# A change to a kernel

A Trainium2 kernel in raw Bass. Each change is traced through the code before it is run; then its result is given, and at the end why.

## The inputs

From the reference program:

~~~python
D_MODEL = 1024
BATCH = 1
SEQ = 1024
DEPTH = 2
DEC_BATCH = 8
DEC_SEQ = 8
PAST_LEN = 512
PAGE_SIZE = 128
N_A_LAYERS = DEPTH // 2
N_B_LAYERS = DEPTH - N_A_LAYERS
D_RNN = (D_MODEL * 5) // 4
RG_BLOCKS = 16
RG_BLOCK_W = D_RNN // RG_BLOCKS
RG_CONV_W = 4
RG_C = 8.0
N_HEADS = 16
HEAD_DIM = 64
Q_BLOCK = 128
D_FF = 3 * D_MODEL
FFN_CONV_W = 3
EPS = 1e-6
kernel_name = 'yoco_rglru_fox_convffn_step'
~~~

The reference program's inputs, by name, type and shape:

~~~text
x_prompt: float32 [1, 1024, 1024]
x_sample: float32 [8, 8, 1024]
c_prompt: float32 [1, 1024]
c_sample: float32 [8, 1024]
cache_k: float32 [40, 128, 16, 64]
cache_v: float32 [40, 128, 16, 64]
cache_logf: float32 [40, 128, 16]
page_table: int32 [8, 4]
state_rglru_conv: float32 [1, 8, 3, 1280]
state_rglru_h: float32 [1, 8, 1280]
state_ffn_conv: float32 [2, 8, 2, 6144]
mod_w: float32 [2, 1024, 6144]
mod_b: float32 [2, 6144]
norm_mix_g: float32 [2, 1024]
norm_ffn_g: float32 [2, 1024]
rg_w_in: float32 [1, 1024, 2560]
rg_conv_w: float32 [1, 4, 1280]
rg_conv_b: float32 [1, 1280]
rg_wa: float32 [1, 16, 80, 80]
rg_ba: float32 [1, 1280]
rg_wx: float32 [1, 16, 80, 80]
rg_bx: float32 [1, 1280]
rg_lambda: float32 [1, 1280]
rg_w_out: float32 [1, 1280, 1024]
kv_norm_g: float32 [1024]
kv_mod_w: float32 [1024, 2048]
kv_mod_b: float32 [2048]
kv_w: float32 [1024, 2064]
kv_b_f: float32 [16]
fa_wq: float32 [1, 1024, 1024]
fa_wo: float32 [1, 1024, 1024]
ffn_w_up: float32 [2, 1024, 6144]
ffn_conv_w: float32 [2, 3, 6144]
ffn_conv_b: float32 [2, 6144]
ffn_w_down: float32 [2, 3072, 1024]
final_norm_g: float32 [1024]
~~~

## The kernel

This version passes the check below. Parts that the changes do not touch are left out, as marked.

~~~python
from contextlib import ExitStack, contextmanager
import concourse.bass as bass
from concourse import mybir
ALU = mybir.AluOpType
ACT = mybir.ActivationFunctionType
F32 = mybir.dt.float32
F32R = mybir.dt.float32r
BF16 = mybir.dt.bfloat16
AX_X = mybir.AxisListType.X
P = 128
D = 1024
KT = D // P
SEQ = 1024
NB, TD = 8, 8
TS = NB * TD
PAD = 2
S0 = SEQ + PAD
T = S0 + TS
PC = S0 // 3
TC = SEQ + TS
# ... lines 21 to 25 left out
FT = D_FF // P
GC = 4
# ... lines 28 to 31 left out
EPS = 1e-6
# ... lines 33 to 56 left out
NORMS = [(mod_at(0, SH1), mod_at(0, SC1)), (mod_at(0, SH2), mod_at(0, SC2)), (KV_SH, KV_SC),
         (mod_at(1, SH1), mod_at(1, SC1)), (mod_at(1, SH2), mod_at(1, SC2)), None]
# ... lines 59 to 76 left out
XW = 4
# ... lines 78 to 87 left out
        done = min(MOD_SLICES, done + (4 if kind == "r" else BURST))
    return done
# ... lines 90 to 95 stand in the diff
    return min(QUARTER * j, T - QUARTER)
U_RG, U_OUT, U_FFN, U_LF, U_D = 2 * RT, 2 * KT, 2 * FT + NG * GC, 2, KT
UNITS_1 = U_RG + U_OUT + U_FFN + U_LF + 3 * U_D
UNITS_2 = U_D + U_FFN
# ... lines 100 to 105 stand in the diff
    def next(self, k=1):
        self.n += k
        return self.n + self.loop
    def now(self):
        return self.n + self.loop
@contextmanager
def rounds(eng, trips, per):
    before = [(c, c.n, c.loop) for c in per]
    with eng.Fori(0, trips) as i:
        for c, k in per.items():
            c.loop = c.loop + i * k
        yield i
    for c, n, loop in before:
        assert c.n - n == per[c], (c.sem, c.n - n, per[c])
        c.n, c.loop = n + per[c] * trips, loop
def trunk(nc, I, O):
# ... lines 122 to 124 left out
    def at(name, off, shape, dt=F32):
        size = 4 if dt != BF16 else 2
        for s in shape[1:]:
            size *= s
        placed.append(off + size)
        assert off + size <= 212832, (name, off + size)
        return nc.alloc_sbuf_tensor_at(name, shape, dt, offset=B0 + off, align_bytes=4)
# ... lines 132 to 139 left out
    TB = T * 4
    O_X, O_HN, O_R3, O_W, O_C = 0, KT * TB, 3 * KT * TB, 3 * KT * TB + 65408, 3 * KT * TB + 65408 + 6 * UNIT * 4
# ... lines 142 to 147 stand in the diff
    WL = w("WL", [P, 2, UNIT], F32R)
    c = Area(O_C, 212832)
    MOD = c("MOD", [P, MT, NV])
    MODB = c("MODB", [P, MT])
    NGAIN = c("NGAIN", [P, 6, KT])
    RS_OFF = c.off
    RS = c("RS", [P, T])
    ID = c("ID", [P, P])
    ONES = c("ONES", [P, P])
    IDB = c("IDB", [P, P], BF16)
    MSKB = c("MSKB", [P, P], BF16)
    RGP = c("RGP", [P, RT, 8])
    SP4 = c("SP4", [P, RT])
    SPT = c("SPT", [P, 4, RT])
    H0 = c("H0", [P, RT, NB])
    KVB = c("KVB", [NH, 1])
    CT = c("CT", [P, KT, NV])
    SG = c("SG", [P, KT, NV])
# ... lines 166 to 171 stand in the diff
    CQ_OFF = c.off
    CQ = c("CQ", [P, KT, NH])
    HST = at("HST", CQ_OFF, [P, RT, NV])
    EA = c("EA", [P, P])
    BM = c("BM", [P, NB])
    MQ = c("MQ", [P, TD])
# ... lines 178 to 182 left out
    CUM_OFF = c.off
    CUM = c("CUM", [NH, SEQ])
    TNS = at("TNS", CUM_OFF, [P, KT, TS])
    CUMM = at("CUMM", CUM_OFF, [P, PAST + TS])
    CUMS = at("CUMS", RS_OFF, [P, PAST + TS])
    MKS = at("MKS", RS_OFF + 4 * (PAST + TS), [P, NB, TS])
    n_ = Area(O_R3, O_W)
    TN = n_("TN", [P, 2, T])
    n_.off = O_R3 + 2 * TB
    SV = n_("SV", [P, 4, QUARTER])
    assert n_.off <= O_R3 + 16384
    n_.off = O_R3 + 2 * GC * TB
    SQ = n_("SQ", [P, 2, T])
    ACC = n_("ACC", [P, T])
    MU = [at(f"MU{n}", O_R3 + (16384 + 4096 * n if n < 4 else 48000 + 4096 * (n - 4)), [P, 2, 512]) for n in range(8)]
    CTP = at("CTP", CUM_OFF + 2048, [P, KT, 32])
# ... lines 199 to 227 left out
    WF = 2 + S0 + NB * (2 + TD)
    FU = f("FU", [P, 2, WF])
    FC = f("FC", [P, 2, T])
    FHALO = f("FHALO", [P, 2 * FT, NB * 2])
    FST = f("FST", [P, 2 * FT, 2 * NV])
    FCW = f("FCW", [P, 2 * FT, 4])
# ... lines 234 to 246 left out
    TQ = kv("TQ", [P, 2, T])
# ... lines 248 to 274 left out
    VB = [a(f"VB{n}", [P, NPG, D]) for n in range(2)]
    OS = a("OS", [P, 2 * P])
# ... lines 277 to 279 left out
    EAK = [w2(f"EAK{e}", [P, P]) for e in range(2)]
    EAP = w2("EAP", [P, P])
    KN = w2("KN", [P, KT, TS])
    VST = w2("VST", [P, KT, TS])
# ... lines 284 to 287 left out
    VN = b("VN", [TS, D])
    SS = [b(f"SS{e}", [P, KEYS]) for e in range(2)]
    PTS = at("PTS", CUM_OFF, [P, NPG + 1, P])
    LFP = CUMM[:, 0:PAST]
    OH = at("OH", O_HN, [P, KT, T], F32R)
    OL = at("OL", O_R3, [P, KT, T], F32R)
    KSC = nc.dram_tensor("k_split", [NH, 2, HD, SEQ], F32, kind="Internal").ap()
# ... lines 295 to 297 left out
    NCS = nc.dram_tensor("logs", [NH, 2, SEQ], F32, kind="Internal").ap()
# ... lines 299 to 306 stand in the diff
        const_rows kq_in0 kq_in1 kq_in2 kq_in3 x_kept x_again v_in0 v_in1 s_ready max_done exp_done inv_done p_normed turned0 turned1 pt_act pt_dve weighed
# ... lines 308 to 310 left out
    S = {n: ctx.enter_context(nc.semaphore(n)) for n in names}
# ... lines 312 to 317 left out
    def req(ap):
        return ap.rearrange("p (b t) -> p b t", b=NB)
    def three(ap):
        return ap.rearrange("p (b x) -> p b x", b=3)
    def prompt(slot, rows=P):
        return three(PS[0:rows, SLOT[slot]:SLOT[slot] + 1536])[:, :, 0:PC]
    def sample(slot, rows=P):
        o = SLOT[slot] + 1024 + SEQ - 2 * PC
        return PS[0:rows, o:o + TS]
    def two(ap):
        return ap.rearrange("p (b x) -> p b x", b=2)
    def two_banks(slot):
# ... lines 330 to 335 stand in the diff
        def weights(first, units, peel, left_out=0):
            k = 0
            if peel:
                for u in range(2):
                    sp.dma_start(WRAW[:, u, :], I["wstream"][u]).then_inc(S[f"w_raw{u}"], 16)
                k = 1
            with sp.Fori(k, units // 2) as i:
# ... lines 343 to 351 stand in the diff
        def first_slice(x):
            if x > 7:
                sp.wait_ge(S["mods_used"], x - 7)
# ... lines 355 to 430 left out
        def keys(k):
            for g, page in enumerate(pages[k]):
                sp.dma_start(KB[k % 3][:, g, :, :], I["cache_k"][page]).then_inc(S[f"kb_in{k % 3}"], 16)
# ... lines 434 to 472 left out
    def _(pool):
# ... lines 474 to 477 left out
        raw, hi = [Count(S["w_raw0"]), Count(S["w_raw1"])], Count(S["pool_hi"])
# ... lines 479 to 495 left out
        def attention():
            for g in range(GROUPS):
                for a, qt in enumerate(TILE_QT[g % 2]):
                    for e in range(2):
# ... lines 500 to 502 left out
                        L = (qt + 1) * P
# ... lines 504 to 520 left out
    def _(pe):
        split = Count(S["split_done"])
        free = [Count(S["free0"]), Count(S["free1"])]
        ready = [S["ready0"], S["ready1"]]
        acc, hn, hh = Count(S["dve_acc"], 2), Count(S["dve_lo"], 1), Count(S["act_hi"])
# ... lines 526 to 531 stand in the diff
            for n, k in enumerate(kts):
                if fresh:
                    pe.wait_ge(fresh.sem, fresh.next())
# ... lines 535 to 541 left out
        def unit_job(u, xh, xl, fresh=None):
            pe.wait_ge(split.sem, split.next())
            pe.wait_ge(free[u].sem, free[u].next())
            job(u, tiles(WH, u), tiles(WL, u), xh, xl, range(KT), fresh=fresh).then_inc(ready[u], 1)
        def two_units(roots_in_psum=True, between=None):
# ... lines 547 to 576 left out
            for k, units in [(k, (0, 1)) for k in range(2, SHARED)] + [(k, (u,)) for u in range(2) for k in range(SHARED, KT)]:
# ... lines 578 to 583 left out
                if units[0] == 0:
                    pe.wait_ge(hn.sem, hn.next())
                for u in units:
# ... lines 587 to 592 stand in the diff
                unit_job(1, xh, xl)
                pairs -= 1
            with rounds(pe, pairs, {split: 2, free[0]: 1, free[1]: 1}):
                for u in range(2):
                    unit_job(u, xh, xl)
        def sums():
# ... lines 599 to 604 left out
            for u in range(2):
                pe.wait_ge(sq.sem, sq.next(1 if u else KT - 1))
                for j in range(4):
                    mm = pe.matmul(PS[32 * j:32 * j + 32, 0:QUARTER], ONES[:, 0:32],
                                   SQ[:, u, quarter(j):quarter(j) + QUARTER], start=False, stop=True, skip_group_check=True)
            mm.then_inc(ready[0], 1)
        def spread():
            pe.wait_ge(rows_done.sem, rows_done.next())
# ... lines 613 to 618 stand in the diff
        def mod_product(x, buf, sem, landed):
# ... lines 620 to 623 left out
                pe.wait_ge(S["mods_tile"], c - 1)
# ... lines 625 to 682 left out
        def out_pair(fresh=None):
            for u in range(2):
                for s in range(2):
                    if u == 0:
                        pe.wait_ge(free[s].sem, free[s].next())
                    pe.wait_ge(split.sem, split.next())
                    job(s, tiles(WH, s), tiles(WL, s), YH, YL, range(RH * u, RH * u + RH), u == 0, u == 1,
                        fresh if s == 0 else None).then_inc(ready[s] if u else S["used_pe"], 1)
# ... lines 691 to 699 stand in the diff
                    pe.wait_ge(act_chunk.sem, chunks)
                    for u in range(2):
                        pe.wait_ge(split.sem, split.next())
# ... lines 703 to 707 left out
            def last_down():
                chunks = act_chunk.next(GC)
                for v in range(4):
# ... lines 711 to 714 left out
                    for part in (range(GC - 1), range(GC - 1, GC)):
                        for s in range(2):
# ... lines 717 to 720 left out
                            at_ = (s * GC + part[0]) * P
                            mm = job(s, lambda n: WH[:, u, at_ + n * P:at_ + (n + 1) * P],
                                     lambda n: WL[:, u, at_ + n * P:at_ + (n + 1) * P], AH, AL, part,
# ... lines 724 to 741 stand in the diff
            for x in (HH, HL):
                for j in range(4):
                    mm = pe.matmul(PS[32 * j:32 * j + NH, 0:LOGQ], LFW[:, k, :],
# ... lines 745 to 751 stand in the diff
            v_kept.next()
            if not first:
                pe.wait_ge(v_kept.sem, v_kept.now())
# ... lines 755 to 759 left out
        turn_values(0, first=True)
# ... lines 761 to 765 left out
        two_units(roots_in_psum=False, between=lambda: turn_values(1))
# ... lines 767 to 898 left out
        turn_back(NB - 1)
# ... lines 900 to 907 stand in the diff
        ready, free = [Count(S["ready0"]), Count(S["ready1"])], [S["free0"], S["free1"]]
        sq_free, x_done, var, tn = Count(S["dve_acc"]), Count(S["x_done"]), Count(S["dve_var"]), Count(S["dve_tn"])
        spread = Count(S["rs_psum"])
        me = Count(S["act_self"])
# ... lines 912 to 915 left out
        def chain(ins):
            ins.then_inc(me.sem, 1)
            act.wait_ge(me.sem, me.next())
        def got(s):
            act.wait_ge(ready[s].sem, ready[s].next())
            act.sem_inc(S["used_act"], 1)
        def squares(made=None):
            with rounds(act, KT // 2, {sq_free: 2} | ({made: 2} if made else {})) as i:
                for u in range(2):
                    if made:
# ... lines 926 to 933 stand in the diff
        def kept(j):
            act.wait_ge(spread.sem, spread.next())
            a, b = QUARTER * j, min(QUARTER * j + QUARTER, T)
# ... lines 937 to 939 left out
        def high(n, tiles=range(KT)):
            for k in tiles:
                sh = NORMS[n][0] + k
                if k == 0 and n != 3:
                    kept(0)
                    for j in range(4):
                        if j < 3:
                            kept(j + 1)
                        act.wait_ge(tn.sem, tn.next())
                        a, b = QUARTER * j, min(QUARTER * j + QUARTER, SEQ)
                        ins = act.activation(HH[:, 0, a:b], TN[:, 0, a:b], ACT.Identity, bias=MOD[:, sh, 0:1])
                        if j in (1, 2):
                            ins.then_inc(S["hi_part"], 1)
                else:
                    act.wait_ge(tn.sem, tn.next())
                    ins = act.activation(HH[:, k, 0:SEQ], (TQ if n == 3 else TN)[:, k % 2, 0:SEQ], ACT.Identity,
                                         bias=MOD[:, sh, 0:1])
                ins.then_inc(S["act_hi"], 1)
                if k == 1:
                    act.wait_ge(S["dve_tns"], n + 1)
                    act.activation(HH[:, :, SEQ:TC], TNS[:], ACT.Copy).then_inc(S["act_his"], 1)
        def norm(n, sums=True):
# ... lines 962 to 974 stand in the diff
        conv_free, pair_free, tanh_ = Count(S["conv_free"]), Count(S["pair_free"]), Count(S["act_tanh"])
        for jt in range(2):
            act.dma_start(GW[:, jt], I["rg_gate_w"][jt]).then_inc(S[f"gate_w{jt}"], 16)
# ... lines 978 to 1034 left out
        for s in range(2):
            ready[s].next(KT // 2)
        act_rdy = Count(S["act_ready"])
# ... lines 1038 to 1054 stand in the diff
                act.activation(AH[:, c, 0:TC], FC[:, 0, 0:TC], ACT.Copy).then_inc(S["f_hi"], 1)
            def down():
                for s in range(2):
# ... lines 1058 to 1068 stand in the diff
                with rounds(act, GC - 1, ones) as c:
# ... lines 1070 to 1081 stand in the diff
        v_turned, v_kept = Count(S["v_turned"]), Count(S["v_kept"])
        def staged(s, where):
# ... lines 1084 to 1088 left out
        def halves_out(s, to, i):
            act.wait_ge(free[s], ready[s].now() + 1)
            for half in range(2):
                src = (SLO if half else SHI)
# ... lines 1093 to 1108 stand in the diff
        chain(act.activation(LE[:], LA[:], ACT.Exp, scale=-1.0))
        act.activation(LE[:], LE[:], ACT.Ln, bias=ONES[0:NH, 0:1]).then_inc(S["lf_e"], 1)
        act.wait_ge(S["lf_ready"], 1)
        act.dma_start(O["lf"], LF[:]).then_inc(S["lf_out"], 16)
# ... lines 1113 to 1121 stand in the diff
            act.wait_ge(v_turned.sem, v_turned.next())
            act.wait_ge(vout[u].sem, vout[u].next(16))
# ... lines 1124 to 1240 left out
        heads_back(NB - 1)
# ... lines 1242 to 1248 stand in the diff
            kept(j)
# ... lines 1250 to 1254 left out
    def _(dve):
        ready, free = [Count(S["ready0"]), Count(S["ready1"])], [S["free0"], S["free1"]]
        sq, root, hi = Count(S["act_sq"]), Count(S["act_root"]), Count(S["act_hi"])
        roots = Count(S["rs_root"])
        accs, los = Count(S["dve_acc"], 2), Count(S["dve_lo"], 1)
        me = Count(S["dve_self"])
        TT, TSC, STT = dve.tensor_tensor, dve.tensor_scalar, dve.scalar_tensor_tensor
        def chain(ins):
            ins.then_inc(me.sem, 1)
            dve.wait_ge(me.sem, me.next())
        def got(s):
            dve.wait_ge(ready[s].sem, ready[s].next())
        def add_square(u):
# ... lines 1268 to 1280 stand in the diff
            chain(TT(z, z, v, ALU.mult))
            STT(y, z, 1.5, y, ALU.add, ALU.mult).then_inc(S["rs_rows"], 1)
        def first_scaled(n):
            for j in range(4):
                a, b = QUARTER * j, min(QUARTER * j + QUARTER, SEQ)
                dve.wait_ge(root.sem, root.next())
                STT(TN[:, 0, a:b], X[:, 0, a:b], MOD[:, NORMS[n][1], 0:1], RS[:, a:b], ALU.mult, ALU.mult)\
                    .then_inc(S["dve_tn"], 1)
# ... lines 1289 to 1295 stand in the diff
            chain(TT(TNS[:], X[:, :, S0:T], RS[:, S0:T].unsqueeze(1).broadcast_to([P, KT, TS]), ALU.mult))
            t = TNS[:].rearrange("p k (b t) -> p k b t", b=NB)
            by, plus = (MOD[:, c:c + KT, 1:NV].unsqueeze(3).broadcast_to([P, KT, NB, TD]) for c in (sc, sh))
            chain(TT(t, t, by, ALU.mult))
            TT(t, t, plus, ALU.add).then_inc(S["dve_tns"], 1)
# ... lines 1301 to 1308 stand in the diff
            los.next()
        def norm(n, sums=True):
            if sums:
                rms()
            if n != 3:
                first_scaled(n)
            else:
                scaled(n, 0)
            scaled(n, 1)
# ... lines 1318 to 1323 stand in the diff
        def residual(s, k, gate, per_unit=1):
            got(s)
# ... lines 1326 to 1334 left out
        dve.sem_inc(S["dve_acc"], 2)
        dve.sem_inc(S["dve_lo"], 1)
# ... lines 1337 to 1365 stand in the diff
        chain(dve.memset(ACC[:], 0.0))
# ... lines 1367 to 1369 left out
            dve.tensor_copy(MROW[:], PS[:, o:o + STRIP]).then_inc(S["mods_row"], 1)
# ... lines 1371 to 1376 left out
              .then_inc(S["mods_tile"], 1)
# ... lines 1378 to 1382 left out
        dve.sem_inc(free[1], 1)
# ... lines 1384 to 1392 stand in the diff
        chain(gained(0))
        norm(0, sums=False)
        def all_mods():
            dve.wait_ge(S["mods_tile"], CHUNKS)
# ... lines 1397 to 1480 left out
        def residuals(gate, per_unit=1):
# ... lines 1482 to 1499 stand in the diff
        xdone = Count(S["x_done"])
        dve.wait_ge(xdone.sem, xdone.next(KT))
# ... lines 1502 to 1508 stand in the diff
            def taps(n):
# ... lines 1510 to 1538 left out
            with rounds(dve, NG - 1, {ready[0]: 8, ready[1]: 8, me: GC * 5 + KT,
# ... lines 1540 to 1543 left out
                with rounds(dve, GC - 1, ones) as c:
# ... lines 1545 to 1554 stand in the diff
            for j in range(4):
# ... lines 1556 to 1570 left out
        k_hi = Count(S["k_hi"])
        def keys_low(s):
            got(s)
            dve.wait_ge(k_hi.sem, k_hi.next(2))
            TT(SLO[:, s, 0:2 * PC].rearrange("p (b x) -> p b x", b=2), prompt(s)[:, 0:2, :],
               SHI[:, s, 0:2 * PC].rearrange("p (b x) -> p b x", b=2).bitcast(F32), ALU.subtract)
            TT(SLO[:, s, 2 * PC:SEQ], prompt(s)[:, 2, 0:SEQ - 2 * PC], SHI[:, s, 2 * PC:SEQ].bitcast(F32),
               ALU.subtract).then_inc(free[s], 1)
        def queries_low(s):
# ... lines 1580 to 1582 left out
            STT(SLO[:, s, 0:2 * PC].rearrange("p (b x) -> p b x", b=2), prompt(s)[:, 0:2, :], c,
# ... lines 1584 to 1594 stand in the diff
            ready[s].next(KT // 2)
        dve.wait_ge(S["lf_out"], 16)
        dve.wait_ge(S["cum_out"], 32)
        norm(3, sums=False)
# ... lines 1599 to 1714 left out
N_CONSTS = 11
# ... lines 1716 to 1735 left out
    def ffn(l):
        up, dn = a["ffn_w_up"][l], a["ffn_w_down"][l]
        def pair(n):
            return [unit(cols(up, P * n, P * n + P)), unit(cols(up, D_FF + P * n, D_FF + P * n + P))]
        def down(g):
            r0 = g * GC * P
            return [unit(*(cols(dn, P * o, P * o + P, r0, r0 + GC * P) for o in (2 * v, 2 * v + 1))) for v in range(4)]
        out = []
        for g in range(NG):
            out += pair(GC * g)
            if g:
                out += down(g - 1)
            for c in range(1, GC):
                out += pair(GC * g + c)
        return out + down(NG - 1)
# ... lines 1751 to 1771 left out
    par = np.stack([chan(v) for v in (*a["rg_conv_w"][0], a["rg_conv_b"][0], a["rg_ba"][0], a["rg_bx"][0],
                                      a["rg_lambda"][0])], 2)
# ... lines 1774 to 1812 left out
    arrays, ins, outs = {}, {}, {}
    for name, v in _layouts(inputs).items():
        arrays[f"in_{name}"] = np.ascontiguousarray(v)
        ins[name] = nc.dram_tensor(f"in_{name}", v.shape, mybir.dt.from_np(v.dtype), kind="ExternalInput").ap()
# ... lines 1817 to 1832 left out
~~~

## The check

Each version is built for the chip and then run in the instruction-level simulator with its race detector on. The run must end, and the outputs must be finite and agree with the reference within bounds. A version can fail by a data race, a semaphore race, a deadlock, NaN or inf, wrong values, a read of memory that it has not written, or a refusal by the build. The simulator fills memory that was never written with NaN and refuses most reads of bytes that still belong to an earlier tile.

## Change 1, to the kernel above

~~~diff
--- before.py
+++ after.py
@@ -90,6 +90,12 @@
 def chunk_ended(item):
     a, b = (slices_done(x) // KT for x in (item, item + 1))
     return 2 + a if b > a else None
+RAW_HI = {1: (0, 1, 2, 3, 4, 10, 11, 12), 2: tuple(range(KT)), 4: tuple(range(KT, 2 * KT))}
+RAW_LO = {1: (8, 9, 5, 6, 7, 13, 14, 15), 2: tuple(range(KT, 2 * KT)), 4: tuple(range(KT))}
+RAW_ORDER = (1, 2, 4)
+ROOT_ORDER = (3, 0, 1, 2)
+def raw_needed(n, k):
+    return max(r for r in range(KT) for t in (RAW_HI[n][r], RAW_LO[n][r]) if t in (k, KT + k)) + 1
 QUARTER = 273
 ROOT_AT = (0, 1536, 2048, 2560)
 def quarter(j):
@@ -100,6 +106,7 @@
 SHARED = 5
 PIECES = ((0, PC), (PC, 2 * PC), (2 * PC, TC))
 LOGQ = TC // 4
+RAW_PIECES = ((0, PC), (PC, 2 * PC), (2 * PC, SEQ))
 class Count:
     def __init__(self, sem, n=0):
         self.sem, self.n, self.loop = sem, n, 0
@@ -142,6 +149,7 @@
     X = at("X", O_X, [P, KT, T])
     HH = at("HH", O_HN, [P, KT, T], F32R)
     HL = at("HL", O_HN + KT * TB, [P, KT, T], F32R)
+    HN = at("HN", O_HN, [P, 2 * KT, T], F32R)
     w = Area(O_W, O_C)
     WRAW = w("WRAW", [P, 2, UNIT])
     WH = w("WH", [P, 2, UNIT], F32R)
@@ -166,6 +174,7 @@
     ZERO = c("ZERO", [P, 1])
     WARM = c("WARM", [P, 1])
     TINY = c("TINY", [P, 1])
+    SHC = c("SHC", [P, 2])
     NM = c("NM", [P, 4])
     SUM = c("SUM", [P, 4])
     RI = c("RI", [P, 4])
@@ -299,8 +308,9 @@
     PS = ctx.enter_context(nc.psum_tensor("PS", [P, 8 * 512], F32))
     SLOT = (0, 1536)
     names = """w_raw0 w_raw1 pool_hi split_done used_pe used_act used_dve ready0 ready1 free0 free1
-        mu0 mu1 mu2 mu3 mu4 mu5 mu6 mu7 ms0 ms1 ms2 ms3 ms4 ms5 mods_used consts filled sigmoid silu mods_row mods_turned mods_tile mods_done lam_exp sp_done x_in
+        mu0 mu1 mu2 mu3 mu4 mu5 mu6 mu7 ms0 ms1 ms2 ms3 ms4 ms5 mods_used c_in consts filled sigmoid silu mods_row mods_turned mods_tile mods_done lam_exp sp_done x_in
         act_sq dve_acc dve_var rs_root rs_rows rs_psum act_root hi_part act_his act_hi dve_tn dve_tns dve_lo act_self dve_self
+        raw_hi raw_lo raw_main raw_scaled raw_shift raw_used raw_smp sums_done
         rg_halo gate_w0 gate_w1 conv_free xc_ready act_tanh act_sqrt pair_free late_done hn_free
         y_hi y_ready x_done x_back rst_out ffn_in ffn_out f_conv f_gelu f_prod f_hi act_ready
         kv_out0 kv_out1 k_hi split_out0 split_out1 v_staged v_turned v_kept v_out0 v_out1 lf_w lf_logits lf_e lf_ready lf_out cum_out q_ready
@@ -330,6 +340,8 @@
         return two(PS[:, SLOT[slot]:SLOT[slot] + 1024])[:, :, 0:PC]
     def third_bank(slot):
         return PS[:, SLOT[slot] + 1024:SLOT[slot] + 1024 + TC - 2 * PC]
+    def third_prompt(slot):
+        return PS[:, SLOT[slot] + 1024:SLOT[slot] + 1024 + SEQ - 2 * PC]
     block = ctx.enter_context(nc.Block())
     @block.sync
     def _(sp):
@@ -343,9 +355,7 @@
                 for u in range(2):
                     sp.wait_ge(S["split_done"], first + i * 2 + u - 1 - left_out)
                     sp.dma_start(WRAW[:, u, :], I["wstream"][i * 2 + first + u]).then_inc(S[f"w_raw{u}"], 16)
-        for dst, src in ((CT, "cT"), (MODB, "mod_b"), (NGAIN, "gains"), (ID, "ident"), (CQ, "mask"),
-                         (RGP, "rg_par"), (H0, "rg_h0"), (KVB, "kv_b"), (EA, "pick_head"), (BM, "req_rows"), (MQ, "pick_q")):
-            sp.dma_start(dst[:], I[src]).then_inc(S["consts"], 16)
+        sp.dma_start(CT[:], I["cT"]).then_inc(S["c_in"], 16)
         def mod_slice(x):
             c, k = x // KT, x % KT
             return I["mod_w"].rearrange("(c i h) p k x -> c h p k i x", i=2, h=2)[c, k // 4][:, k % 4]
@@ -526,6 +536,8 @@
         sq, rows_done = Count(S["act_sq"]), Count(S["rs_rows"])
         part, his = Count(S["hi_part"]), Count(S["act_his"])
         act_chunk = Count(S["act_ready"], 1)
+        raw_hi, raw_lo, kept = Count(S["raw_hi"]), Count(S["raw_lo"]), Count(S["act_root"])
+        samples_in = Count(S["raw_smp"])
         def tiles(t, u):
             return lambda n: t[:, u, n * P:(n + 1) * P]
         def job(slot, wh, wl, xh, xl, kts, first=True, last=True, fresh=None):
@@ -587,6 +599,78 @@
                     mm = part_of(k, u, (0, 1, 2), True)
                     if k == KT - 1:
                         mm.then_inc(ready[u], 1)
+        def raw_units(n):
+            def part(u, k, w_, x, tiles_of, first, last):
+                for c, (lo, hi) in enumerate(RAW_PIECES):
+                    o = SLOT[u] + 512 * c
+                    mm = pe.matmul(PS[:, o:o + hi - lo], w_[:, u, k * P:(k + 1) * P], HN[:, tiles_of[n][k], lo:hi],
+                                   start=first, stop=last)
+                return mm
+            def high(u, k):
+                part(u, k, WH, HN, RAW_HI, k == 0, False)
+                part(u, k, WL, HN, RAW_HI, False, False)
+            def low(u, k):
+                return part(u, k, WH, HN, RAW_LO, False, k == KT - 1)
+            def samples_and_shift(u):
+                o = SLOT[u] + 1024 + SEQ - 2 * PC
+                for k in range(KT):
+                    for w_, x in ((WH, HH), (WL, HH), (WH, HL)):
+                        mm = pe.matmul(PS[:, o:o + T - SEQ], w_[:, u, k * P:(k + 1) * P], x[:, k, SEQ:T], start=False,
+                                       stop=k == KT - 1 and x is HL, skip_group_check=True)
+                mm.then_inc(S["raw_shift"], 1)
+            def square_sums():
+                pe.wait_ge(acc.sem, acc.next(KT - 2))
+                acc.next(2)
+                for j in range(4):
+                    pe.matmul(PS[32 * j:32 * j + 32, 3072:3072 + QUARTER], ONES[:, 0:32],
+                              ACC[:, quarter(j):quarter(j) + QUARTER], start=True, stop=True, skip_group_check=True)
+                for u in range(2):
+                    pe.wait_ge(sq.sem, sq.next(1 if u else KT - 1))
+                    for j in range(4):
+                        mm = pe.matmul(PS[32 * j:32 * j + 32, 3072:3072 + QUARTER], ONES[:, 0:32],
+                                       SQ[:, u, quarter(j):quarter(j) + QUARTER], start=False, stop=True,
+                                       skip_group_check=True)
+                mm.then_inc(S["sums_done"], 1)
+            def spread_two(half):
+                if half:
+                    pe.wait_ge(kept.sem, kept.next(2))
+                    kept.next(2)
+                else:
+                    pe.wait_ge(rows_done.sem, rows_done.next())
+                for i in range(2):
+                    j, o = ROOT_ORDER[2 * half + i], 3072 + 512 * i
+                    pe.matmul(PS[:, o:o + QUARTER], ONES[32 * j:32 * j + 1, :], SV[32 * j:32 * j + 1, 2, :],
+                              start=True, stop=True).then_inc(S["rs_psum"], 1)
+            hh.next(KT)
+            his.next()
+            for u in range(2):
+                pe.wait_ge(split.sem, split.next())
+            pe.wait_ge(free[0].sem, free[0].next())
+            for k in range(KT):
+                pe.wait_ge(raw_hi.sem, raw_hi.next())
+                high(0, k)
+                if k == 3:
+                    square_sums()
+            pe.wait_ge(free[1].sem, free[1].next())
+            for k in range(KT // 2):
+                high(1, k)
+                if k % 2:
+                    spread_two(k // 2)
+            for k in range(KT):
+                pe.wait_ge(raw_lo.sem, raw_lo.next())
+                mm = low(0, k)
+            mm.then_inc(S["raw_main"], 1)
+            for k in range(KT // 2):
+                low(1, k).then_inc(S["raw_used"], 1)
+            pe.wait_ge(samples_in.sem, samples_in.next())
+            samples_and_shift(0)
+            for k in range(KT // 2, KT):
+                high(1, k)
+                mm = low(1, k)
+                if k < KT - 1:
+                    mm.then_inc(S["raw_used"], 1)
+            mm.then_inc(S["raw_main"], 1)
+            samples_and_shift(1)
         def proj(xh, xl, pairs, fresh=None):
             if fresh:
                 unit_job(0, xh, xl, fresh)
@@ -613,6 +697,7 @@
             for j, o in enumerate(ROOT_AT):
                 pe.matmul(PS[:, o:o + QUARTER], ONES[32 * j:32 * j + 1, :], SV[32 * j:32 * j + 1, 2, :],
                           start=True, stop=True).then_inc(S["rs_psum"], 1)
+            kept.next(4)
         def norm():
             sums()
             spread()
@@ -691,9 +776,9 @@
         out_pair(y)
         with rounds(pe, KT // 2 - 1, {split: 4, free[0]: 1, free[1]: 1}):
             out_pair()
-        def ffn():
-            def up(pairs):
-                proj(HH, HL, pairs)
+        def ffn(n):
+            def up(pairs, fresh=None):
+                proj(HH, HL, pairs, fresh)
             def down():
                 chunks = act_chunk.next(GC)
                 with rounds(pe, 2, {split: 2, free[0]: 2, free[1]: 2}):
@@ -724,18 +809,18 @@
                                      first=part[0] == 0, last=part[0] > 0)
                             if part[0]:
                                 mm.then_inc(ready[s], 1)
-            two_units()
-            up(GC - 1)
+            raw_units(n)
+            up(GC - 1, hn)
             with rounds(pe, NG - 1, {split: 12, free[0]: 8, free[1]: 8, act_chunk: GC}):
                 for u in range(2):
                     unit_job(u, HH, HL)
                 down()
                 up(GC - 1)
             last_down()
-        norm()
-        ffn()
-        norm()
-        two_units()
+        ffn(1)
+        raw_units(2)
+        unit_job(0, HH, HL, hn)
+        unit_job(1, HH, HL)
         pe.wait_ge(S["lf_w"], 16)
         pe.wait_ge(free[0].sem, free[0].next())
         for k in range(KT):
@@ -745,7 +830,7 @@
                                    x[:, k, LOGQ * j:LOGQ * j + LOGQ].bitcast(F32),
                                    start=k == 0 and x is HH, stop=k == KT - 1 and x is HL, skip_group_check=True)
         mm.then_inc(ready[0], 1)
-        proj(HH, HL, KT // 2 - 1)
+        proj(HH, HL, KT // 2 - 2)
         v_staged, v_kept = Count(S["v_staged"]), Count(S["v_kept"], -1)
         def turn_values(u, first=False):
             pe.wait_ge(v_staged.sem, v_staged.next())
@@ -900,8 +985,7 @@
         pe.wait_ge(S["os_ready"], NB)
         pe.wait_ge(S["o_ready"], KT)
         proj(OH, OL, KT // 2)
-        norm()
-        ffn()
+        ffn(4)
         norm()
     @block.scalar
     def _(act):
@@ -926,8 +1010,9 @@
                         act.wait_ge(made.sem, made.next())
                     act.wait_ge(sq_free.sem, sq_free.next())
                     act.activation(SQ[:, u, :], X[:, i * 2 + u, :], ACT.Square).then_inc(S["act_sq"], 1)
-        def roots():
-            ready[0].next()
+        def roots(own_ready=True):
+            if own_ready:
+                ready[0].next()
             act.activation(WARM[:], ONES[:, 0:1], ACT.Abs_reciprocal_sqrt)
             act.wait_ge(var.sem, var.next())
             act.activation(SV[:, 2, :], SV[:, 0, :], ACT.Abs_reciprocal_sqrt).then_inc(S["rs_root"], 1)
@@ -962,13 +1047,53 @@
             if sums:
                 roots()
             high(n)
-        act.wait_ge(S["consts"], 16 * N_CONSTS)
+        raw_scaled, raw_shift = Count(S["raw_scaled"]), Count(S["raw_shift"])
+        def square(u, k):
+            act.wait_ge(x_done.sem, x_done.next())
+            act.wait_ge(sq_free.sem, sq_free.next())
+            act.activation(SQ[:, u, :], X[:, k, :], ACT.Square).then_inc(S["act_sq"], 1)
+        def raw_high(n, k, tile):
+            act.activation(HN[:, tile, 0:SEQ], X[:, k, 0:SEQ], ACT.Copy, scale=MOD[:, NORMS[n][1] + k, 0:1])\
+               .then_inc(S["raw_hi"], 1)
+        def shifted(u):
+            act.wait_ge(raw_shift.sem, raw_shift.next())
+            act.sem_inc(S["used_act"], 1)
+            act.wait_ge(raw_scaled.sem, raw_scaled.next())
+            o = SLOT[u] + 1024 + TC - 2 * PC
+            chain(act.activation(SHC[:], PS[:, o:o + 2], ACT.Copy))
+            act.activation(two_banks(u), two_banks(u), ACT.Identity, bias=SHC[:, 0:1])
+            act.activation(third_prompt(u), third_prompt(u), ACT.Identity, bias=SHC[:, 0:1]).then_inc(ready[u].sem, 1)
+        def raw_norm(n, beside):
+            roots(own_ready=False)
+            for i, j in enumerate(ROOT_ORDER):
+                act.wait_ge(spread.sem, spread.next())
+                a, b = QUARTER * j, min(QUARTER * j + QUARTER, T)
+                o = 3072 + 512 * (i % 2) + a - quarter(j)
+                act.activation(RS[:, a:b], PS[:, o:o + b - a], ACT.Copy).then_inc(S["act_root"], 1)
+            act.wait_ge(S["dve_tns"], n + 1)
+            sh = NORMS[n][0]
+            act.activation(HH[:, :, TC:T], MOD[:, sh:sh + KT, 0:1].broadcast_to([P, KT, T - TC]), ACT.Copy)
+            act.activation(HH[:, :, SEQ:TC], TNS[:], ACT.Copy).then_inc(S["act_his"], 1)
+            for k in range(KT):
+                act.wait_ge(S["raw_used"], (KT - 1) * RAW_ORDER.index(n) + min(raw_needed(n, k), KT - 1))
+                if raw_needed(n, k) == KT:
+                    act.wait_ge(S["raw_main"], 2 * RAW_ORDER.index(n) + 2)
+                act.wait_ge(tn.sem, tn.next())
+                act.activation(HH[:, k, 0:SEQ], (TQ if n == 2 else TN)[:, k % 2, 0:SEQ], ACT.Identity,
+                               bias=MOD[:, sh + k, 0:1]).then_inc(S["act_hi"], 1)
+                if k in beside:
+                    beside[k]()
+        for dst, src in ((ID, "ident"), (MODB, "mod_b"), (NGAIN, "gains"), (RGP, "rg_par"), (CQ, "mask"),
+                         (H0, "rg_h0"), (KVB, "kv_b"), (EA, "pick_head"), (BM, "req_rows"), (MQ, "pick_q")):
+            act.dma_start(dst[:], I[src]).then_inc(S["consts"], 16)
+        act.wait_ge(S["c_in"], 16)
+        act.activation(SG[:], CT[:], ACT.Sigmoid).then_inc(S["sigmoid"], 1)
         act.wait_ge(S["filled"], 3)
-        act.activation(SG[:], CT[:], ACT.Sigmoid).then_inc(S["sigmoid"], 1)
+        act.wait_ge(S["x_in"], 16)
+        squares()
+        act.wait_ge(S["consts"], 16 * (N_CONSTS - 1))
         chain(act.activation(SPT[:, 0, :], RGP[:, :, 7], ACT.Abs))
         act.activation(SPT[:, 1, :], SPT[:, 0, :], ACT.Exp, scale=-1.0).then_inc(S["lam_exp"], 1)
-        act.wait_ge(S["x_in"], 16)
-        squares()
         norm(0)
         act.dma_start(RHALO[:], I["rg_halo"]).then_inc(S["rg_halo"], 16)
         act.wait_ge(S["rg_halo"], 16)
@@ -1038,17 +1163,29 @@
         conv, prod = Count(S["f_conv"]), Count(S["f_prod"])
         loads, stores = Count(S["ffn_in"]), Count(S["ffn_out"])
         def ffn(layer):
+            def up_out(n, s):
+                fu = FU[:, s, 2 + S0:WF].rearrange("p (b t) -> p b t", b=NB)
+                act.activation(three(FU[:, s, 2:2 + S0]), prompt(s), ACT.Copy)
+                act.activation(fu[:, :, 2:2 + TD], req(sample(s)), ACT.Copy)
+                act.activation(fu[:, :, 0:2], FHALO[:, n + FT * s, :].rearrange("p (b t) -> p b t", b=NB), ACT.Copy)
+            def tap_out(n, s):
+                par = dict(scale=FCW[:, n + FT * s, 2:3], bias=FCW[:, n + FT * s, 3:4])
+                act.activation(two(FC[:, s, 0:2 * PC]), two_banks(s), ACT.Identity, **par)
+                act.activation(FC[:, s, 2 * PC:TC], third_bank(s), ACT.Identity, **par).then_inc(free[s], 1)
             def chunk(n, c):
                 act.wait_ge(act_rdy.sem, act_rdy.next())
                 for s in range(2):
                     got(s)
-                    fu = FU[:, s, 2 + S0:WF].rearrange("p (b t) -> p b t", b=NB)
-                    act.activation(three(FU[:, s, 2:2 + S0]), prompt(s), ACT.Copy)
-                    act.activation(fu[:, :, 2:2 + TD], req(sample(s)), ACT.Copy)
-                    act.activation(fu[:, :, 0:2], FHALO[:, n + FT * s, :].rearrange("p (b t) -> p b t", b=NB), ACT.Copy)
-                    par = dict(scale=FCW[:, n + FT * s, 2:3], bias=FCW[:, n + FT * s, 3:4])
-                    act.activation(two(FC[:, s, 0:2 * PC]), two_banks(s), ACT.Identity, **par)
-                    act.activation(FC[:, s, 2 * PC:TC], third_bank(s), ACT.Identity, **par).then_inc(free[s], 1)
+                    up_out(n, s)
+                    tap_out(n, s)
+                gated(c)
+            def first_up(s):
+                if s == 0:
+                    act.wait_ge(act_rdy.sem, act_rdy.next())
+                    act.wait_ge(loads.sem, loads.next(32))
+                act.wait_ge(ready[s].sem, ready[s].next())
+                up_out(0, s)
+            def gated(c):
                 act.wait_ge(conv.sem, conv.next())
                 act.activation(FC[:, 0, 0:TC], FC[:, 0, 0:TC], ACT.Gelu_apprx_tanh).then_inc(S["f_gelu"], 1)
                 act.wait_ge(prod.sem, prod.next())
@@ -1058,11 +1195,20 @@
                     ready[s].next(KT // 2)
             act.dma_start(FHALO[:], I["ffn_halo"][layer]).then_inc(S["ffn_in"], 16)
             act.dma_start(FCW[:], I["ffn_par"][layer]).then_inc(S["ffn_in"], 16)
-            norm(1 if layer == 0 else 4)
-            act.wait_ge(loads.sem, loads.next(32))
+            n = 1 if layer == 0 else 4
+            if n == 1:
+                act.wait_ge(S["used_pe"], KT)
+                for k in range(KT - 2):
+                    raw_high(n, k, RAW_HI[n][k])
+            for k in range(KT - 2, KT):
+                square(k % 2, k)
+                raw_high(n, k, RAW_HI[n][k])
+            raw_norm(n, {0: lambda: shifted(0), 1: lambda: first_up(0), 2: lambda: tap_out(0, 0),
+                         4: lambda: shifted(1), 5: lambda: first_up(1), 6: lambda: tap_out(0, 1)})
+            gated(0)
             ones = {ready[0]: 1, ready[1]: 1, act_rdy: 1, conv: 1, prod: 1}
-            with rounds(act, GC, ones) as c:
-                chunk(c, c)
+            with rounds(act, GC - 1, ones) as c:
+                chunk(c + 1, c + 1)
             with rounds(act, NG - 1, {ready[0]: 8, ready[1]: 8, act_rdy: GC, conv: GC, prod: GC}) as g:
                 chunk(g * GC + GC, 0)
                 down()
@@ -1070,12 +1216,19 @@
                     chunk(g * GC + c + (GC + 1), c + 1)
             down()
             x_done.next((NG - 1) * KT)
-            squares(x_done)
+            if layer == 0:
+                with rounds(act, KT // 2, {sq_free: 2, x_done: 2}) as i:
+                    for u in range(2):
+                        square(u, i * 2 + u)
+                        raw_high(2, i * 2 + u, i * 2 + u)
+            else:
+                squares(x_done)
             act.dma_start(O["fst"][layer], FST[:]).then_inc(S["ffn_out"], 16)
             act.wait_ge(stores.sem, stores.next(16))
-        squares(x_done)
+        with rounds(act, KT // 2 - 1, {sq_free: 2, x_done: 2}) as i:
+            for u in range(2):
+                square(u, i * 2 + u)
         ffn(0)
-        norm(2)
         out = [Count(S[f"kv_out{n}"]) for n in range(2)]
         parts = [Count(S[f"split_out{n}"]) for n in range(2)]
         vout = [Count(S[f"v_out{n}"]) for n in range(2)]
@@ -1093,16 +1246,27 @@
                 for e in range(2):
                     act.dma_start(to[i * 4 + (2 * s + e), half], src[HD * e:HD * e + HD, s, :].bitcast(F32))\
                        .then_inc(parts[s].sem, 16)
-        def keys(s, i):
-            got(s)
+        def key_high(s):
             act.wait_ge(parts[s].sem, parts[s].next(64))
             act.activation(SHI[:, s, 0:2 * PC].rearrange("p (b x) -> p b x", b=2), prompt(s)[:, 0:2, :], ACT.Copy)
             act.activation(SHI[:, s, 2 * PC:SEQ], prompt(s)[:, 2, 0:SEQ - 2 * PC], ACT.Copy).then_inc(S["k_hi"], 1)
+        def key_staged(s, i):
             staged(s, O["kv"][i * 2 + s])
             act.sem_inc(S["k_hi"], 1)
+        def keys(s, i):
+            got(s)
+            key_high(s)
+            key_staged(s, i)
             halves_out(s, KSC, i)
+        def first_key(s):
+            shifted(s)
+            act.wait_ge(ready[s].sem, ready[s].next())
+            key_high(s)
+        raw_norm(2, {0: lambda: first_key(0), 1: lambda: key_staged(0, 0), 3: lambda: halves_out(0, KSC, 0),
+                     4: lambda: first_key(1), 5: lambda: key_staged(1, 0)})
+        halves_out(1, KSC, 0)
         for s in range(2):
-            keys(s, 0)
+            keys(s, 1)
         ready[0].next()
         act.wait_ge(S["lf_logits"], 1)
         chain(act.activation(LA[:], LZ[:], ACT.Abs))
@@ -1113,9 +1277,9 @@
         act.wait_ge(S["lf_ready"], 4)
         act.dma_start(NCS[:, 0, :], LH[:].bitcast(F32)).then_inc(S["cum_out"], 16)
         act.dma_start(NCS[:, 1, :], LL[:].bitcast(F32)).then_inc(S["cum_out"], 16)
-        with rounds(act, KT // 2 - 1, {ready[0]: 1, ready[1]: 1, me: 2} | {o: 16 for o in out} | {o: 64 for o in parts}) as i:
+        with rounds(act, KT // 2 - 2, {ready[0]: 1, ready[1]: 1, me: 2} | {o: 16 for o in out} | {o: 64 for o in parts}) as i:
             for s in range(2):
-                keys(s, i + 1)
+                keys(s, i + 2)
         for n in range(2):
             act.wait_ge(parts[n].sem, parts[n].now() + 64)
         def values_split(u, pair):
@@ -1242,7 +1406,10 @@
         for s in range(2):
             ready[s].next(KT // 2)
         act.wait_ge(S["os_ready"], NB)
-        squares(x_done)
+        with rounds(act, KT // 2 - 1, {sq_free: 2, x_done: 2}) as i:
+            for u in range(2):
+                square(u, i * 2 + u)
+                raw_high(4, i * 2 + u, i * 2 + u + KT)
         ffn(1)
         roots()
         for j in range(4):
@@ -1268,13 +1435,22 @@
             dve.wait_ge(sq.sem, sq.next())
             TT(ACC[:], ACC[:], SQ[:, u, :], ALU.add).then_inc(accs.sem, 1)
             dve.wait_ge(accs.sem, accs.next())
-        def rms():
-            got(0)
+        sums_done = Count(S["sums_done"])
+        def variance(raw=False):
+            if raw:
+                dve.wait_ge(sums_done.sem, sums_done.next())
+            else:
+                got(0)
             sq.next(2)
             dve.sem_inc(accs.sem, 2)
             accs.next(2)
+            o = 3072 if raw else 0
+            TSC(SV[:, 0, :], PS[:, o:o + QUARTER], 1.0 / D, EPS, ALU.mult, ALU.add).then_inc(S["dve_var"], 1)
+        def rms():
+            variance()
+            newton()
+        def newton():
             v, r, y, z = (SV[:, n, :] for n in range(4))
-            TSC(v, PS[:, 0:QUARTER], 1.0 / D, EPS, ALU.mult, ALU.add).then_inc(S["dve_var"], 1)
             dve.wait_ge(var.sem, var.next())
             dve.wait_ge(roots.sem, roots.next())
             chain(STT(z, y, -0.5, y, ALU.mult, ALU.mult))
@@ -1289,7 +1465,7 @@
             dve.sem_inc(free[0], 1)
         def scaled(n, k):
             sc = NORMS[n][1] + k
-            STT((TQ if n == 3 else TN)[:, k % 2, 0:SEQ], X[:, k, 0:SEQ], MOD[:, sc, 0:1], RS[:, 0:SEQ], ALU.mult, ALU.mult)\
+            STT((TQ if n in (2, 3) else TN)[:, k % 2, 0:SEQ], X[:, k, 0:SEQ], MOD[:, sc, 0:1], RS[:, 0:SEQ], ALU.mult, ALU.mult)\
                 .then_inc(S["dve_tn"], 1)
         def scaled_samples(n):
             sh, sc = NORMS[n]
@@ -1301,8 +1477,8 @@
         def lowered(n, k):
             dve.wait_ge(hi.sem, hi.next())
             sh = NORMS[n][0] + k
-            ins = STT(HL[:, k, 0:SEQ], (TQ if n == 3 else TN)[:, k % 2, 0:SEQ], MOD[:, sh, 0:1], HH[:, k, 0:SEQ].bitcast(F32), ALU.add, ALU.subtract)
-            if k == 0:
+            ins = STT(HL[:, k, 0:SEQ], (TQ if n in (2, 3) else TN)[:, k % 2, 0:SEQ], MOD[:, sh, 0:1], HH[:, k, 0:SEQ].bitcast(F32), ALU.add, ALU.subtract)
+            if k == 0 and n not in RAW_ORDER:
                 dve.wait_ge(S["act_his"], n + 1)
                 ins = TT(HL[:, :, SEQ:TC], TNS[:], HH[:, :, SEQ:TC].bitcast(F32), ALU.subtract)
             ins.then_inc(los.sem, 1)
@@ -1318,6 +1494,44 @@
             scaled_samples(n)
             for k in range(KT):
                 lowered(n, k)
+                if k + 2 < KT:
+                    dve.wait_ge(los.sem, los.now())
+                    scaled(n, k + 2)
+        raw_hi = Count(S["raw_hi"])
+        def raw_low(n, k, high, low):
+            dve.wait_ge(raw_hi.sem, raw_hi.next())
+            STT(HN[:, low, 0:SEQ], X[:, k, 0:SEQ], MOD[:, NORMS[n][1] + k, 0:1], HN[:, high, 0:SEQ].bitcast(F32),
+                ALU.mult, ALU.subtract).then_inc(S["raw_lo"], 1)
+        def rooted(n, u):
+            dve.wait_ge(S["raw_main"], 2 * RAW_ORDER.index(n) + u + 1)
+            TT(two_banks(u), two_banks(u), two(RS[:, 0:2 * PC]), ALU.mult)
+            TT(third_prompt(u), third_prompt(u), RS[:, 2 * PC:SEQ], ALU.mult).then_inc(S["raw_scaled"], 1)
+        def raw_norm(n, beside):
+            def lows(tiles):
+                for k in tiles:
+                    raw_low(n, k, RAW_HI[n][k], RAW_LO[n][k])
+            lows(range(KT - 2, KT) if n == 2 else range(3))
+            variance(raw=True)
+            if n != 2:
+                lows((3,))
+            newton()
+            if n != 2:
+                lows(range(4, KT))
+            dve.wait_ge(root.sem, root.next())
+            scaled_samples(n)
+            dve.wait_ge(root.sem, root.next(3))
+            sh = NORMS[n][0]
+            dve.wait_ge(S["act_his"], n + 1)
+            TT(HL[:, :, SEQ:TC], TNS[:], HH[:, :, SEQ:TC].bitcast(F32), ALU.subtract)
+            TT(HL[:, :, TC:T], MOD[:, sh:sh + KT, 0:1].broadcast_to([P, KT, T - TC]), HH[:, :, TC:T].bitcast(F32),
+               ALU.subtract).then_inc(S["raw_smp"], 1)
+            rooted(n, 0)
+            scaled(n, 0)
+            scaled(n, 1)
+            for k in range(KT):
+                lowered(n, k)
+                if k in beside:
+                    beside[k]()
                 if k + 2 < KT:
                     dve.wait_ge(los.sem, los.now())
                     scaled(n, k + 2)
@@ -1337,29 +1551,30 @@
         dve.sem_inc(S["conv_free"], 1)
         dve.sem_inc(S["pair_free"], 1)
         dve.sem_inc(S["act_ready"], 1)
-        dve.wait_ge(S["consts"], 16 * N_CONSTS)
         chain(dve.memset(CTP[:], 0.0))
-        chain(dve.tensor_copy(IDB[:], ID[:]))
-        chain(dve.tensor_copy(MSKB[:], CQ[:].rearrange("p q h -> p (q h)")))
+        dve.wait_ge(S["c_in"], 16)
         dve.wait_ge(S["sigmoid"], 1)
         TT(CTP[:, :, 0:NV], CT[:], SG[:], ALU.mult).then_inc(S["silu"], 1)
-        lam = RGP[:, :, 7]
-        dve.wait_ge(S["lam_exp"], 1)
-        e, z, z2, acc_ = SPT[:, 1, :], SPT[:, 2, :], SPT[:, 3, :], SPT[:, 0, :]
-        chain(TSC(z, e, 2.0, None, ALU.add))
-        chain(dve.reciprocal(z, z))
-        chain(TT(z, z, e, ALU.mult))
-        chain(TT(z2, z, z, ALU.mult))
-        chain(dve.memset(acc_, 1.0 / 17))
-        for n in (15, 13, 11, 9, 7, 5, 3, 1):
-            chain(TT(acc_, acc_, z2, ALU.mult))
-            chain(TSC(acc_, acc_, 1.0 / n, None, ALU.add))
-        chain(TT(acc_, acc_, z, ALU.mult))
-        chain(TSC(z, lam, -1.0, 0.0, ALU.mult, ALU.max))
-        chain(TSC(acc_, acc_, 8.0, None, ALU.mult))
-        chain(STT(SP4[:], z, 4.0, acc_, ALU.mult, ALU.add))
-        TSC(SPT[:, 1, :], SP4[:], -2.0, None, ALU.mult).then_inc(S["sp_done"], 1)
         dve.sem_inc(free[0], 1)
+        def lambda_tables():
+            chain(dve.tensor_copy(IDB[:], ID[:]))
+            chain(dve.tensor_copy(MSKB[:], CQ[:].rearrange("p q h -> p (q h)")))
+            lam = RGP[:, :, 7]
+            dve.wait_ge(S["lam_exp"], 1)
+            e, z, z2, acc_ = SPT[:, 1, :], SPT[:, 2, :], SPT[:, 3, :], SPT[:, 0, :]
+            chain(TSC(z, e, 2.0, None, ALU.add))
+            chain(dve.reciprocal(z, z))
+            chain(TT(z, z, e, ALU.mult))
+            chain(TT(z2, z, z, ALU.mult))
+            chain(dve.memset(acc_, 1.0 / 17))
+            for n in (15, 13, 11, 9, 7, 5, 3, 1):
+                chain(TT(acc_, acc_, z2, ALU.mult))
+                chain(TSC(acc_, acc_, 1.0 / n, None, ALU.add))
+            chain(TT(acc_, acc_, z, ALU.mult))
+            chain(TSC(z, lam, -1.0, 0.0, ALU.mult, ALU.max))
+            chain(TSC(acc_, acc_, 8.0, None, ALU.mult))
+            chain(STT(SP4[:], z, 4.0, acc_, ALU.mult, ALU.add))
+            TSC(SPT[:, 1, :], SP4[:], -2.0, None, ALU.mult).then_inc(S["sp_done"], 1)
         def gained(n):
             blk = MOD[:, NORMS[n][1]:NORMS[n][1] + KT, :]
             return STT(blk, blk, 1.0, NGAIN[:, n, :].unsqueeze(2).broadcast_to([P, KT, NV]), ALU.add, ALU.mult)
@@ -1384,9 +1599,11 @@
         dve.wait_ge(S["x_in"], 16)
         for k in range(KT - 2):
             add_square(k % 2)
+        dve.wait_ge(S["consts"], 16 * (N_CONSTS - 1))
         mod_rows(0)
         rms()
         mod_tiles(0)
+        lambda_tables()
         mod_rows(1)
         mod_tiles(1)
         dve.wait_ge(S["mods_tile"], 2)
@@ -1482,18 +1699,25 @@
             with rounds(dve, KT // 2, {ready[0]: 1, ready[1]: 1, me: 2}) as i:
                 for s in range(2):
                     residual(s, i * 2 + s, gate, per_unit)
-        def last_residuals(gate, per_unit=1):
+        def last_residuals(gate, per_unit=1, early=False):
+            def low(k):
+                if early:
+                    raw_low(2, k, k, k + KT)
             chain(dve.memset(ACC[:], 0.0))
             residual(0, 0, gate, per_unit)
             residual(1, 1, gate, per_unit)
             add_square(0)
-            with rounds(dve, KT // 2 - 2, {ready[0]: 1, ready[1]: 1, me: 2, sq: 2, accs: 2}) as i:
+            low(0)
+            with rounds(dve, KT // 2 - 2, {ready[0]: 1, ready[1]: 1, me: 2, sq: 2, accs: 2} | ({raw_hi: 2} if early else {})) as i:
                 residual(0, i * 2 + 2, gate, per_unit)
                 add_square(1)
+                low(i * 2 + 1)
                 residual(1, i * 2 + 3, gate, per_unit)
                 add_square(0)
+                low(i * 2 + 2)
             residual(0, KT - 2, gate, per_unit)
             add_square(1)
+            low(KT - 3)
             residual(1, KT - 1, gate, per_unit)
         dve.wait_ge(S["y_ready"], RT)
         last_residuals(mod_at(0, G1))
@@ -1502,7 +1726,8 @@
         gel, fhi, loads = Count(S["f_gelu"]), Count(S["f_hi"]), Count(S["ffn_in"])
         def ffn(layer):
             gate = mod_at(layer, G2)
-            norm(1 if layer == 0 else 4)
+            n = 1 if layer == 0 else 4
+            raw_norm(n, {3: lambda: rooted(n, 1)})
             dve.wait_ge(S["dve_lo"], KT * (2 if layer == 0 else 5) + 1)
             chain(dve.memset(FU[:, :, 0:2], 0.0))
             dve.wait_ge(loads.sem, loads.next(32))
@@ -1545,10 +1770,9 @@
                     taps(g * GC + c + (GC + 1))
                     finish(c + 1)
             dve.wait_ge(S["act_ready"], FT * (layer + 1) + 1)
-            last_residuals(gate, 2)
+            last_residuals(gate, 2, early=layer == 0)
             dve.wait_ge(xdone.sem, xdone.next(NG * KT))
         ffn(0)
-        norm(2)
         def forget_logs():
             got(0)
             dve.memset(LF[:, SEQ:S0], 0.0)
@@ -1584,11 +1808,13 @@
                 SHI[:, s, 0:2 * PC].rearrange("p (b x) -> p b x", b=2).bitcast(F32), ALU.mult, ALU.subtract)
             STT(SLO[:, s, 2 * PC:SEQ], prompt(s)[:, 2, 0:SEQ - 2 * PC], c, SHI[:, s, 2 * PC:SEQ].bitcast(F32),
                 ALU.mult, ALU.subtract).then_inc(free[s], 1)
+        raw_norm(2, {1: lambda: keys_low(0), 3: lambda: rooted(2, 1)})
         dve.wait_ge(S["dve_lo"], 3 * KT + 1)
+        keys_low(1)
         for s in range(2):
             keys_low(s)
         forget_logs()
-        with rounds(dve, KT // 2 - 1, {ready[0]: 1, ready[1]: 1, k_hi: 4}):
+        with rounds(dve, KT // 2 - 2, {ready[0]: 1, ready[1]: 1, k_hi: 4}):
             for s in range(2):
                 keys_low(s)
         for s in range(2):
~~~

### Trace

1. The diff in order.
- RAW_HI/RAW_LO tables, `raw_needed`, RAW_PIECES: tile indices into new alias `HN` (16 tiles over HH and HL).
- `SHC`, 8 bytes per partition. New semaphores c_in, raw_*, sums_done. `third_prompt`: slot bank 2 or 5, columns 0:340.
- SP: only CT stays there; ten constants move to ACT.
- PE: `raw_units` replaces sums, spread and two_units for norms 1, 2 and 4, with banks 0-5 for products and banks 6-7 for sums and roots.
- ACT: `square`, `raw_high`, `shifted`, `raw_norm`; chunk split into up_out, tap_out and gated; first keys interleaved.
- DVE: `variance`/`newton` split, `raw_low`, `rooted`, `raw_norm`, TQ for n=2, lambda tables moved later, last_residuals with `early`.

2. Constants. The ACT list has 10 entries, 160 increments; both printed waits are `16 * (N_CONSTS - 1)` = 160. CT has c_in 16, awaited by ACT before Sigmoid and by DVE before the product. `lambda_tables` waits lam_exp, which ACT raises before `norm(0)`, so it does not depend on a later DVE action. This closes. The SHC space total cannot be formed.

3. Can HH be overwritten while raw tiles are still read? For n=1, k=0 maps to tiles 0 and 8, needed 1; k=2 to tiles 2 and 10, `RAW_HI[5]` = 10, needed 6; k=4 to tiles 4 and 12, needed 8; k=7 needed 8. PE raises raw_used four times, then three: 7 per norm. ACT waits `7*index + min(needed, 7)` and, for 8, raw_main `2*index + 2`. The Trainium skill's TensorE page says MATMULs complete in program order, and both passes of slot 0 precede those of slot 1. Closed.

4. The first raw tiles of n=1. ACT waits `used_pe` >= 8: four out_pairs, two u=0 jobs each, give 8. The placement of YH and YL is left out; the table (0-4, then 10-12) fits first halves of two ten-tile arrays. The low tiles follow DVE's last `got(1)`, after all output products. For n=4, high tiles 8-15 are not OH, and lows into tiles 0-7 follow the last residual. No fault visible.

5. Square sums. PE's `acc` starts at 2 and `next(6)` = 8, six added squares. `sq` then waits for 7 and 8. DVE's variance waits sums_done, reads 3072:3345 in bank 6, and adds the missing 2 to dve_acc. Roots: spread_two(0) waits rs_rows, hence after the DVE read of bank 6; it fills banks 6 and 7. spread_two(1) waits act_root for both copies. ROOT_ORDER is 3,0,1,2; quarter(3)=817 and a=819, so the copy starts at bank offset 2 and RS 819:1090 covers the samples for the first `root.next()`. Closed, including bank use.

6. Semaphore balance. The old norm took and returned one extra free[0] and one ready[0]. The raw path uses neither for sums. `shifted(u)` raises ready[u] once and used_act once, as one unit's `got` did. PE's next job on slot 0 waits free[0], raised by `tap_out(0,0)` or `keys_low(0)`, so its ready increment cannot meet ACT's wait. `kept.next(4)` in the ordinary spread and 2+2 in the raw one agree with four act_root each. raw_lo for n=2: tile 0, then 1,2 and 3,4, then 5, then 6,7 gives 8. Closed.

7. Does the interleave lock? n=2: DVE at k=1 waits two k_hi; ACT gives one in first_key(0) at k=0 and one in key_staged at k=1, for which TQ tile 1 was already issued. halves_out(0) at k=3 waits free[0], raised by DVE at k=1. first_key(1) at k=4 needs rooted(2,1), done by DVE at k=3; it needs raw_main for slot 1, which needs only raw tiles and raw_smp. n=1: tap_out(0,0) at k=2 and shifted(1) at k=4 have the same shape; ACT's k=4 waits raw_main 2, which PE reaches without HH main columns. No cycle.

8. Products. SEQ-2*PC = 340. Main columns of the third piece are 0:340, samples and shift 340:406, SHC reads 404:406. k=0 `start=True` on the third piece clears bits for the whole bank, so the first sample matmul with `start=False` overwrites and later ones add. HH and HL columns TC:T are written by ACT and DVE before raw_smp. (raw product × RS) + W·shift is the wanted value. Values close. The DVE multiply has one PSUM and one SBUF input, legal.

9. Who touches bank 2 between raw_main and raw_shift? PE: `mm.then_inc(S["raw_main"], 1)` on low(0,7), then four low(1,k), then `samples_in` wait, then `samples_and_shift(0)`, 24 matmuls into bank 2 columns 340:406, all four quadrants. DVE: `...then_inc(S["raw_smp"], 1)`, then rooted(0): `wait_ge(S["raw_main"], 1)`, a multiply over banks 0 and 1, then `TT(third_prompt(u), third_prompt(u), RS...)`, reading and writing bank 2. The columns are disjoint, so no bytes race. But the Trainium skill's PSUM page says any two engines on one bank × quadrant collide even at disjoint columns, and asks for a guard by bank.

10. Is there an order after all? DVE waits only raw_main, signalled before the sample matmuls. PE waits only raw_smp, signalled before rooted. raw_scaled is awaited by ACT alone, and raw_shift likewise by ACT alone. Neither PE nor DVE learns of the other. For slot 1 it is tighter: raw_main from low(1,7) is followed at once by samples_and_shift(1) into bank 5 while DVE, at k=3, may run `rooted(n, 1)` on bank 5. The DVE's first multiply spans 684 columns, roughly 0.7 µs plus fixed cost, so one timing could keep them apart; nothing enforces it. The pair stays open.

11. ACT's turn is guarded: `shifted` waits both raw_shift and raw_scaled before touching bank 2. The key path makes DVE wait the second k_hi, after ACT's staging, so banks are handed over there. Only the PE/DVE pair lacks that handover.

12. Remaining: TN against the early FU write. FU's offset is left out; SQ sits at O_R3+8TB, and sums_done precedes. AH[0] is written only in gated(0), after conv, which follows DVE's norm. n=2 moves to TQ in all three readers and writers (scaled, lowered, ACT raw_norm). No fault seen.

13. Weighing: counts, tiles and values agree. The one unguarded access is DVE's `third_prompt` multiply against PE's sample and shift matmuls in bank 2, first met at n=1. It is possible on the schedule rather than certain, and a bank-level detector would report it. The forecast is a PSUM bank conflict, with real room for a pass if only overlapping bytes or actual coincidence count.

Verdict before the run: it fails with a data race (chance of passing: 45 in 100).

### Result

The version failed with a data race.

~~~text
PsumBankConflict: PSUM bank conflict (core 0): DVE READ(PS) and the earlier PE WRITE(PS) both use PSUM bank 2, partitions 0-31, and nothing orders them: the earlier instruction is PE instruction #2999 and engine DVE is only synchronized with PE instructions through #2980.
Prior Instruction I-5336 :  PE Matmult out=[dt.float32@PS_set+1364:[[4096, 128], [1, 66]]] in=[dt.float32r@HH_50_set+3204:[[8720, 128], [1, 66]], dt.float32r@WH_54_set+256:[[2048, 128], [1, 128]]] start_tensor_calc=False stop_tensor_calc=False tile_size=(128, 128) tile_position=(0, 0) 
Current Instruction I-15531 : DVE TensorTensor out=[dt.float32@PS_set+1024:[[4096, 128], [1, 340]]] in=[dt.float32@PS_set+1024:[[4096, 128], [1, 340]], dt.float32@RS_59_set+684:[[1090, 128], [1, 340]]] op=AluOpType.mult  update:S[raw_scaled]++1
~~~

## Trying a fix

Steps 9 and 10 found it: PE #2999, the `k=2` `WH` sample matmul of `samples_and_shift(0)`, meets `third_prompt` in bank 2, while `raw_main` covers only #2980, the last of `low(0,7)`. `rooted` must wait `raw_shift`, covering bank 5 too.

~~~diff
--- before.py
+++ after.py
@@ -1504,5 +1504,5 @@
                 ALU.mult, ALU.subtract).then_inc(S["raw_lo"], 1)
         def rooted(n, u):
-            dve.wait_ge(S["raw_main"], 2 * RAW_ORDER.index(n) + u + 1)
+            dve.wait_ge(S["raw_shift"], 2 * RAW_ORDER.index(n) + u + 1)
             TT(two_banks(u), two_banks(u), two(RS[:, 0:2 * PC]), ALU.mult)
             TT(third_prompt(u), third_prompt(u), RS[:, 2 * PC:SEQ], ALU.mult).then_inc(S["raw_scaled"], 1)
~~~

`raw_shift` rises twice per norm, slot 0 first, on the last matmul into each slot, so the same count formula holds and `raw_main` is implied. DVE raises `raw_smp` before `rooted(n, 0)`, and PE needs nothing from `rooted` to reach either shift, so no cycle appears. The remaining risk is a second fault at n=2 or n=4, in the interleaved keys or in left-out buffer placements; a pass is more likely than not. Chance of passing: 72 in 100.

The patched version passed the check.

The run confirms that waiting `raw_shift` orders both slots, also at the later norms; it says nothing of a chip, where it was not run. The patch cures the fault, but gives up the overlap of the multiply over banks 0 and 1, which needs only `raw_main`, with `low(1, k)` and the sample matmuls. "must wait `raw_shift`" is too strong: only the `third_prompt` multiply needs an order against the sample matmuls, so `raw_main` could stay before the first multiply and the wait on `raw_shift` stand between the two; or, in slot 0, PE could instead wait `raw_scaled` before `samples_and_shift(0)`.

## Why change 1 failed

The deciding rule is the PSUM page's: two engines must not share a bank and quadrant unordered, even at disjoint columns. Before the change `two_units` raised `ready[u]` on its last matmul, and a slot's readers waited for that; the printed code had no DVE multiply by RS in the product banks. The page measured PSUM_COLLISION on trn2 when such accesses coincide; whether these coincide was not run.

The trace in hindsight. The forecast before the first run was right. Steps 9 and 10 decided it, and the result settles the doubt left in 13: missing order alone is enough for the checker.

Step 3 is false in "both passes of slot 0 precede those of slot 1": `high(1, 0)` to `high(1, 3)` are issued before any `low(0, k)`. Its finding holds, since every `raw_used` follows the last `low(0, k)`.

Step 5 is false for n=1 in "`sq` then waits for 7 and 8": norm 0 had taken 8, so the waits are 15 and 16. Likewise "`next(6)` = 8" is likely 16; part of `sums` is left out.

Step 6 is false, as far as `ready[u]` goes, in "as one unit's `got` did": `got` waits for `ready[s]` and raises only `used_act`. The last matmul of a unit raised `ready[u]`, and ACT now raises it in that matmul's place, so the balance holds.

Step 7 is false in "needs only raw tiles and raw_smp": PE also passes its waits on the square sums, `rs_rows`, `act_root` and the free slots first. None of them waits for `rooted(n, 1)`, so no cycle follows.

Steps 4 and 12 rested partly on left-out lines (placement of YH, YL and FU). Step 13 is too narrow in "The one unguarded access", which it places in bank 2: slot 1 has the same gap in bank 5, as step 10 named, and the patched version orders that too.

To carry over. When a change lets one of TensorE, VectorE and ScalarE access a PSUM bank that another of them still uses in the same quadrant, even at other columns, look for waits that order the two accesses, directly or through another engine. A signal from each of the two that only a third engine awaits does not order them, unless that engine passes one on to the other.
